# A change to a kernel

A Trainium2 kernel in Tile. Each change is traced through the code before it is run; then its result is given, and at the end why.

## The inputs

From the reference program:

~~~python
D_MODEL = 1024
BATCH = 1
SEQ = 1024
DEPTH = 2
N_MIXERS = 2
HEAD_DIM = 64
N_Q_HEADS = D_MODEL // HEAD_DIM
N_KV_HEADS = N_Q_HEADS // 4
GROUP = N_Q_HEADS // N_KV_HEADS
Q_DIM = N_Q_HEADS * HEAD_DIM
KV_DIM = N_KV_HEADS * HEAD_DIM
QKV_DIM = Q_DIM + 2 * KV_DIM
WINDOW = 128
BLOCK = 128
ROT_DIM = HEAD_DIM // 4
ROPE_THETA = 500000.0
NEG_INF = -1e30
HGRN_DK = 128
HGRN_HEADS = D_MODEL // HGRN_DK
HGRN_DV = D_MODEL // HGRN_HEADS
CHUNK = 64
D_FF = 4 * D_MODEL
NORM_EPS = 1e-5
N_ATTN_LAYERS = (DEPTH + N_MIXERS - 1) // N_MIXERS
N_HGRN_LAYERS = DEPTH // N_MIXERS
kernel_name = "hybrid_swa_sink_hgrn2_sqrelu"
_drawn_inputs = setup_inputs
def setup_inputs(seed: int = 0) -> dict:
    key = jax.random.key(seed)
    ks = jax.random.split(key, 16)
    f32 = jnp.float32
    def nrm(k, shape, scale):
        return jax.random.normal(k, shape, f32) * scale
    x = jax.random.normal(ks[0], (BATCH, SEQ, D_MODEL), f32)
    positions = jnp.broadcast_to(jnp.arange(SEQ, dtype=jnp.int32)[None, :], (BATCH, SEQ))
    return {
        "x": x,
        "positions": positions,
        "mix_norm": 1.0 + nrm(ks[1], (DEPTH, D_MODEL), 0.02),
        "mlp_norm": 1.0 + nrm(ks[2], (DEPTH, D_MODEL), 0.02),
        "final_norm": 1.0 + nrm(ks[3], (D_MODEL,), 0.02),
        "attn_w_qkv": nrm(ks[4], (N_ATTN_LAYERS, D_MODEL, QKV_DIM), D_MODEL ** -0.5),
        "attn_b_qkv": nrm(ks[5], (N_ATTN_LAYERS, QKV_DIM), 0.02),
        "attn_sinks": nrm(ks[6], (N_ATTN_LAYERS, N_Q_HEADS), 0.5),
        "attn_w_o": nrm(ks[7], (N_ATTN_LAYERS, Q_DIM, D_MODEL), Q_DIM ** -0.5),
        "hgrn_w_in": nrm(ks[8], (N_HGRN_LAYERS, D_MODEL, 4 * D_MODEL), D_MODEL ** -0.5),
        "hgrn_g_norm": 1.0 + nrm(ks[9], (N_HGRN_LAYERS, HGRN_HEADS * HGRN_DV), 0.02),
        "hgrn_w_o": nrm(ks[10], (N_HGRN_LAYERS, HGRN_HEADS * HGRN_DV, D_MODEL), D_MODEL ** -0.5),
        "hgrn_lower_bounds": nrm(ks[11], (DEPTH, HGRN_HEADS * HGRN_DK), 0.1),
        "mlp_w_up": nrm(ks[12], (DEPTH, D_MODEL, D_FF), D_MODEL ** -0.5),
        "mlp_w_down": nrm(ks[13], (DEPTH, D_FF, D_MODEL), D_FF ** -0.5),
    }
def setup_inputs(seed=0):
    import zlib
    import numpy as np
    out = dict(_drawn_inputs(seed))
    spreads = {}
    factors = {'mix_norm': 4.24,
     'final_norm': 8.943,
     'attn_sinks': 37.87,
     'hgrn_g_norm': 22.663,
     'hgrn_lower_bounds': 8.0,
     'mlp_norm': 5.717}
    for name, (base, spread) in spreads.items():
        noise = np.random.default_rng([zlib.crc32(name.encode()), seed]).standard_normal(out[name].shape)
        drawn = base * np.exp(spread * noise) if base else spread * noise
        out[name] = __import__('jax').numpy.asarray(drawn.astype(out[name].dtype))
    for name, factor in factors.items():
        out[name] = (out[name] * factor).astype(out[name].dtype)
    return out
~~~

## The kernel

This version passes the check below. Parts that the changes do not touch are left out, as marked.

~~~python
import heapq
from contextlib import ExitStack
import numpy as np
import concourse.bass as bass
import concourse.tile as tile
from concourse import mybir
from concourse.masks import make_identity
F32 = mybir.dt.float32
F32R = mybir.dt.float32r
I32 = mybir.dt.int32
AF = mybir.ActivationFunctionType
ALU = mybir.AluOpType
AX = mybir.AxisListType
P = 128
T = 1024
D = 1024
KT = D // P
NH = 2
TH = T // NH
FF = 4096
MT = FF // P
EPS = 1e-5
N_PAR = 8 * KT
NHQ = 16
NG = 4
HD = 64
ROT = 16
NBLK = T // P
BPH = NBLK // NH
NEG = -1e30
INV_FREQ = [float(v) for v in np.float32(500000.0) ** (-np.arange(0, ROT, 2, dtype=np.float32) / np.float32(ROT))]
MAGIC = 12582912.0
TWO_PI = (6.28125, 2029.0 / 2**20, 2 * np.pi - 6.28125 - 2029.0 / 2**20)
PI_DOWN = float(np.float32(3.1415925))
BUFS = {"a": 57, "t": 9, "m": 5, "x": 2, "s": 4, "sm": 8, "wr": 2, "wh": 5, "wl": 5, "p": 3, "q": 5}
CH = 64
LEVELS = 6
K_SPANS = ((-1, 3), (2, 6), (5, 8))
class View:
    def __init__(self, buf, steps=(), part=None):
        self.buf, self.steps, self.part = buf, steps, part
    def _then(self, *step):
        return View(self.buf, self.steps + (step,), self.part)
    def only(self, *parts):
        return View(self.buf, self.steps, parts)
    def __getitem__(self, key):
        return self._then("__getitem__", (key,), {})
    def bitcast(self, dt):
        return self._then("bitcast", (dt,), {})
    def unsqueeze(self, axis):
        return self._then("unsqueeze", (axis,), {})
    def to_broadcast(self, shape):
        return self._then("to_broadcast", (shape,), {})
    def rearrange(self, pattern, **kw):
        return self._then("rearrange", (pattern,), kw)
    def place(self):
        ap = self.buf.handle()
        for name, args, kw in self.steps:
            ap = getattr(ap, name)(*args, **kw)
        return ap
class Buf:
    def __init__(self, pool, bufs, shape, dtype, tag, name):
        self.pool, self.bufs, self.shape, self.dtype, self.tag, self.name = pool, bufs, shape, dtype, tag, name
        self.tile = None
        self.writer, self.readers = {}, {}
        self.uses = 0
        self.freed = 0.0
    def keys(self, part):
        return set(self.writer) | set(self.readers) if part is None else {*part, None}
    def conflicts(self, part, writes):
        for k in self.keys(part):
            if k in self.writer:
                yield self.writer[k]
            if writes:
                yield from self.readers.get(k, ())
    def note(self, op, part, writes):
        if not writes:
            for k in part or (None,):
                self.readers.setdefault(k, []).append(op)
        elif part is None:
            self.writer, self.readers = {None: op}, {}
        else:
            for k in part:
                self.writer[k], self.readers[k] = op, []
    def handle(self):
        if self.tile is None:
            self.tile = self.pool.tile(self.shape, self.dtype, tag=self.tag, name=self.name, bufs=self.bufs)
        return self.tile
def place(v):
    return v.place() if isinstance(v, View) else v
class Op:
    __slots__ = ("ways", "tail", "bufs", "first", "wait", "ready", "after", "rank", "engine")
LATENCY = 180.0
WEIGH = 1.0
LEAD = 100
EVACUATE = 100
PLAIN = 2
HK = KT // 2
class Schedule:
    def __init__(self):
        self.ops, self.tags, self.lead = [], {}, 0
    def tile(self, pool, bufs, shape, dtype, tag, name):
        return View(Buf(pool, bufs, shape, dtype, tag, name))
    def add(self, ways, outs, ins, tail=0.0):
        op = Op()
        op.ways, op.tail, op.engine = ways, tail, None
        lead = self.lead
        if any(isinstance(v, View) and v.buf.tag == "p" for v in ins):
            lead = max(lead, EVACUATE)
        op.rank, op.ready, op.after, op.first = (len(self.ops) - lead, len(self.ops)), 0.0, [], []
        before, op.bufs = set(), set()
        for views, writes in ((ins, False), (outs, True)):
            for v in views:
                if isinstance(v, View):
                    op.bufs.add(v.buf)
                    before.update(v.buf.conflicts(v.part, writes))
        for views, writes in ((ins, False), (outs, True)):
            for v in views:
                if isinstance(v, View):
                    v.buf.note(op, v.part, writes)
        before.discard(op)
        for b in op.bufs:
            if b.uses == 0:
                op.first.append(b)
                self.tags.setdefault((id(b.pool), b.tag), []).append(b)
            b.uses += 1
        op.wait = len(before) + len(op.first)
        for o in before:
            o.after.append(op)
        for b in op.first:
            b.opener = op
        self.ops.append(op)
    def order(self):
        free_at, pending, ready, done = {}, {}, {}, []
        slots, queue = {}, {}
        for key, bufs in self.tags.items():
            slots[key] = [0.0] * bufs[0].bufs
            queue[key] = list(reversed(bufs))
        def met(op, t):
            op.ready = max(op.ready, t)
            op.wait -= 1
            if op.wait == 0:
                for e in op.ways:
                    heapq.heappush(pending.setdefault(e, []), (op.ready, op.rank, op))
        def give(key):
            while queue[key] and slots[key]:
                met(queue[key].pop().opener, heapq.heappop(slots[key]))
        for op in self.ops:
            if op.wait == 0:
                for e in op.ways:
                    heapq.heappush(pending.setdefault(e, []), (0.0, op.rank, op))
        for key in self.tags:
            give(key)
        def better_elsewhere(op, e, t):
            waiting = sum(o.ways[e][1] for _, o in ready[e] if not o.engine and len(o.ways) == 1)
            for other, (_, cost) in op.ways.items():
                if other != e:
                    ahead = sum(o.ways[other][1] for r, o in ready.get(other, ()) if r < op.rank and not o.engine)
                    if max(t, free_at.get(other, 0.0)) + ahead + cost < t + op.ways[e][1] + WEIGH * waiting:
                        return True
            return False
        while True:
            best = None
            for e in set(pending) | set(ready):
                p, r = pending.setdefault(e, []), ready.setdefault(e, [])
                t = free_at.get(e, 0.0)
                while p and p[0][2].engine:
                    heapq.heappop(p)
                while r and r[0][1].engine:
                    heapq.heappop(r)
                if not r:
                    if not p:
                        continue
                    t = max(t, p[0][0])
                if best is None or t < best[0]:
                    best = (t, e)
            if best is None:
                break
            t, e = best
            p, r = pending[e], ready[e]
            while p and p[0][0] <= t:
                _, rank, op = heapq.heappop(p)
                heapq.heappush(r, (rank, op))
            left, op = [], None
            while r and op is None:
                rank, o = heapq.heappop(r)
                if o.engine:
                    continue
                if len(o.ways) > 1 and better_elsewhere(o, e, t):
                    left.append((rank, o))
                else:
                    op = o
            for x in left:
                heapq.heappush(r, x)
            if op is None:
                free_at[e] = t + 50.0
                continue
            op.engine, cost = e, op.ways[e][1]
            free_at[e] = t + cost
            end = t + cost + op.tail
            done.append(op)
            for o in op.after:
                met(o, end + (LATENCY if e not in o.ways else 0.0))
            for b in op.bufs:
                b.uses -= 1
                b.freed = max(b.freed, end)
                if b.uses == 0:
                    key = (id(b.pool), b.tag)
                    heapq.heappush(slots[key], b.freed + LATENCY)
                    give(key)
        assert len(done) == len(self.ops)
        return done
    def issue(self):
        for op in self.order():
            op.ways[op.engine][0]()
class Net:
    def __init__(self, ctx, tc, io):
        self.nc, self.io = tc.nc, io
        self.s = Schedule()
        self.n = 0
        self.x = None
        self.pool = ctx.enter_context(tc.tile_pool(name="sb", bufs=1))
        self.pp = ctx.enter_context(tc.tile_pool(name="ps", bufs=1, space=bass.MemoryType.PSUM))
        self.dram = ctx.enter_context(tc.tile_pool(name="dr", bufs=1, space=bass.MemoryType.DRAM))
        nc = self.nc
        self.par = self.const((P, N_PAR))
        self.dma(self.par, io["par"], 4 * P * N_PAR)
        self.ones = self.const((P, P))
        self.memset(self.ones, 1.0)
# ... lines 230 to 235 left out
        self.ident = self.const((P, P))
        self.op("Pool", nc.gpsimd.affine_select, [self.ident], [zero], 300,
                self.ident, zero, [[-1, P]], ALU.not_equal, 1.0, base=0, channel_multiplier=1)
    def tile(self, tag, bufs, shape, dt, pool=None):
        self.n += 1
        return self.s.tile(pool or self.pool, bufs, list(shape), dt, tag, f"{tag}{self.n}")
    def const(self, shape, dt=F32):
        return self.tile(f"c{self.n}", 1, shape, dt)
    def a(self, dt=F32, shape=(P, TH)):
        return self.tile("a", BUFS["a"], shape, dt)
    def t(self, dt=F32, shape=(P, TH), tag="t"):
        return self.tile(tag, BUFS[tag], shape, dt)
    def psum(self, tag="p"):
        return self.tile(tag, BUFS[tag], (P, TH), F32, self.pp)
    def op(self, engine, fn, outs, ins, cost, *args, tail=0.0, **kw):
        self.s.add({engine: self.call(fn, *args, **kw) + (cost,)}, outs, ins, tail)
    def call(self, fn, *args, **kw):
        def issue():
            fn(*[place(a) for a in args], **{k: place(v) for k, v in kw.items()})
        return (issue,)
    def dma(self, out, in_, nbytes):
        self.op("SP", self.nc.sync.dma_start, [out], [in_], max(650.0, nbytes / 360.0), out, in_, tail=2000.0)
    def memset(self, out, value, e="DVE"):
        self.op(e, self.engine(e).memset, [out], [], 300, out, value)
    def engine(self, e):
        return self.nc.gpsimd if e == "Pool" else self.nc.vector
    def act(self, out, in_, func, n=TH, bias=None, scale=1.0, accum=None):
        kw, cost = {}, 110 + n * 0.83
        if bias is not None:
            kw["bias"] = bias
            cost += 95
        if not isinstance(scale, float):
            cost += 95
        if accum is not None:
            kw["accum_out"] = accum
            cost += 95
        self.op("ACT", self.nc.scalar.activation, [out] + [accum] * (accum is not None), [in_, bias, scale], cost,
                out, in_, func, scale=scale, **kw)
    def copy(self, out, in_, n=TH, engines=("ACT",), psum=True):
        ways = {"ACT": self.call(self.nc.scalar.copy, out, in_) + (110 + n * 0.83,)}
        ways["DVE"] = self.call(self.nc.vector.tensor_copy, out, in_) + (70 + n * (1.04 if psum else 0.52),)
        self.s.add({e: ways[e] for e in engines}, [out], [in_])
    def tt(self, e, out, x, y, alu, n=TH):
        cost = {"DVE": 70 + n * 1.04, "Pool": 190 + n * 1.9}
        engines = ("DVE", "Pool") if e == "any" else (e,)
        ways = {e: self.call(self.engine(e).tensor_tensor, out, x, y, alu) + (cost[e],) for e in engines}
        self.s.add(ways, [out], [x, y])
    def stt(self, out, x, scalar, y, op0, op1, n=TH):
        self.op("DVE", self.nc.vector.scalar_tensor_tensor, [out], [x, scalar, y], 70 + n * 1.04,
                out, x, scalar, y, op0, op1)
    def ts(self, e, out, x, s1, s2, op0, op1=None, n=TH, psum=False):
        cost = 70 + n * (1.04 if psum else 0.52) if e == "DVE" else 190 + n * 0.8
        rest = () if op1 is None else (op1,)
        self.op(e, self.engine(e).tensor_scalar, [out], [x, s1, s2], cost, out, x, s1, s2, op0, *rest)
    def mm(self, out, lhsT, rhs, start, stop, n=TH, rate=1.0, **kw):
        self.op("PE", self.nc.tensor.matmul, [out], [lhsT, rhs], n * rate / 2.4, out, lhsT, rhs, start=start, stop=stop, **kw)
    def mm3(self, out, w, x, start, stop, n=TH, **kw):
        (wh, wl), (xh, xl) = w, x
        self.mm(out, wh, xh, start, False, n, **kw)
        self.mm(out, wh, xl, False, False, n, **kw)
        self.mm(out, wl, xh, False, stop, n, **kw)
    def transpose(self, out, in_):
        self.op("PE", self.nc.tensor.transpose, [out], [in_, self.ident], 60, out, in_, self.ident)
    def gain(self, which, kt):
        return self.par[:, which * KT + kt : which * KT + kt + 1]
    def weight(self, src, lo="any"):
        self.s.lead = LEAD
        raw = self.tile("wr", BUFS["wr"], (P, 1024), F32)
        self.dma(raw, src, 4 * P * 1024)
        hi = self.tile("wh", BUFS["wh"], (P, 1024), F32R)
        wl = self.tile("wl", BUFS["wl"], (P, 1024), F32R)
        self.copy(hi, raw, 1024, ("ACT", "DVE"), False)
        self.tt(lo, wl, raw, hi.bitcast(F32), ALU.subtract, 1024)
        self.s.lead = 0
        return hi, wl
    def split(self, src):
        hi, lo = self.a(F32R), self.a(F32R)
        self.copy(hi, src, TH, ("ACT", "DVE"), False)
        self.tt("any", lo, src, hi.bitcast(F32), ALU.subtract)
        return hi, lo
    def load_x(self, halves=range(NH)):
        self.x = self.x or [[None] * NH for _ in range(KT)]
        for hf in halves:
            for kt in range(KT):
                self.x[kt][hf] = self.a()
                self.dma(self.x[kt][hf], self.io["x"][hf, kt], 4 * P * TH)
    def sum_squares(self, tiles, n=TH):
        acc = None
        for x in tiles:
            sq = self.t()[:, :n]
            self.act(sq, x, AF.Square, n)
            if acc is not None:
                self.tt("any", acc, acc, sq, ALU.add, n)
            acc = sq if acc is None else acc
        return acc
    def token_rstd(self, acc, inner=1.0, outer=1.0, n=TH):
        ps = self.psum("q")
# ... lines 333 to 344 left out
    def spread(self, y, n=TH):
        d = self.t()
        for j in range(n // P):
            self.ts("DVE", d[:, j * P : j * P + P].only(j), self.ident, y[:, j : j + 1], None, ALU.mult, None, P)
        r = self.psum("q")[:, :n]
        self.mm(r, self.ones, d[:, :n], True, True, n, 4)
        return r
    def rstd(self, acc, inner=1.0, outer=1.0, n=TH):
        return self.spread(self.token_rstd(acc, inner, outer, n), n)
    def norm(self, which, hf):
        h = []
        r = self.rstd(self.sum_squares([self.x[kt][hf] for kt in range(KT)]))
        for kt in range(KT):
            y = self.t()
            self.stt(y, self.x[kt][hf], self.gain(which, kt), r, ALU.mult, ALU.mult)
            h.append(self.split(y))
        return h
    def scaled(self, which, hf):
        h = []
        for kt in range(KT):
            x, gain = self.x[kt][hf], self.gain(which, kt)
            hi, lo = self.a(F32R), self.a(F32R)
            self.act(hi, x, AF.Copy, scale=gain)
            self.stt(lo, x, gain, hi.bitcast(F32), ALU.mult, ALU.subtract)
            h.append((hi, lo))
        return h, self.token_rstd(self.sum_squares([self.x[kt][hf] for kt in range(KT)]))
    def square_relu(self, m, hf, c, psum):
        r = self.t()
        if psum:
            self.act(r, c, AF.Relu)
            self.stt(r, c, 0.0, r, ALU.max, ALU.mult)
        else:
            self.stt(r, c, 0.0, c, ALU.max, ALU.mult)
        self.hid[m, hf] = self.tile(f"d{self.n}", 1, (P, TH), F32, self.dram)
        self.dma(self.hid[m, hf], r, 4 * P * TH)
    def up(self, m, hf, b):
        if m not in self.w_up:
            self.w_up[m] = self.weight(self.io["up"][self.layer, m])
        hi, lo = self.w_up[m]
        ps = self.psum()
        for kt in range(KT):
            c = slice(kt * P, kt * P + P)
            self.mm3(ps, (hi[:, c], lo[:, c]), b[kt // HK, hf][kt % HK], kt == 0, kt == KT - 1)
        self.square_relu(m, hf, ps, True)
    def mlp_start(self, layer):
        self.layer, self.w_up, self.hid, self.b = layer, {}, {}, {}
        h = self.norm(2 + layer, 0)
        self.spill(0)
        self.b[0, 0], self.b[1, 0] = h[:HK], h[HK:]
    def combine(self):
        b = self.b
        h = self.norm(2 + self.layer, 1)
        self.spill(1)
        b[0, 1], b[1, 1] = h[:HK], h[HK:]
    def combos(self):
        b = self.b
        t = [[] for _ in range(4)]
        for j in range(HK):
            q = {}
            for at in ((0, 1), (0, 0), (1, 1), (1, 0)):
                q[at] = self.t()
                hi, lo = b[at][j]
                self.tt("any", q[at], hi.bitcast(F32), lo.bitcast(F32), ALU.add)
            t1, t2, t3, t4 = (self.t() for _ in range(4))
            self.tt("any", t1, q[0, 1], q[0, 0], ALU.subtract)
            self.tt("any", t2, q[1, 1], t1, ALU.subtract)
            self.tt("any", t3, q[1, 1], q[0, 1], ALU.subtract)
            self.tt("any", t4, q[1, 0], t2, ALU.subtract)
            for k, z in enumerate((t1, t2, t3, t4)):
                t[k].append(self.split(z))
        return t
    def pair(self, m, t):
        raw = [self.tile("wr", BUFS["wr"], (P, 1024), F32) for _ in range(2)]
        self.s.lead = LEAD
        for r, i in zip(raw, (m, m + MT // 2)):
            self.dma(r, self.io["up"][self.layer, i], 4 * P * 1024)
        a = {(i, k): raw[i][:, k * TH : k * TH + TH] for i in range(2) for k in range(2)}
        s1, s2, s3, s4 = (self.t(tag="m")[:, :TH] for _ in range(4))
        self.tt("any", s1, a[1, 0], a[1, 1], ALU.add)
        self.tt("any", s2, s1, a[0, 0], ALU.subtract)
        self.tt("any", s3, a[0, 0], a[1, 0], ALU.subtract)
        self.tt("any", s4, a[0, 1], s2, ALU.subtract)
        w = []
        for x, y in ((a[0, 0], s1), (a[0, 1], s2), (s4, s3), (a[1, 1], None)):
            hi, lo = (self.tile(tag, BUFS[tag], (P, 1024), F32R) for tag in ("wh", "wl"))
            for k, z in enumerate((x, y)):
                if z is not None:
                    c = slice(k * TH, k * TH + TH)
                    h, l = hi[:, c].only(k), lo[:, c].only(k)
                    self.copy(h, z, TH, ("ACT", "DVE"), False)
                    self.tt("any", l, z, h.bitcast(F32), ALU.subtract)
                    w.append((h, l))
        self.s.lead = 0
        a11, ws1, a12, ws2, ws4, ws3, a22 = w
        b = self.b
        def product(ps, w, x, start, stop):
            for j in range(HK):
                c = slice(j * P, j * P + P)
                more = {} if start else {"skip_group_check": True}
                self.mm3(ps, (w[0][:, c], w[1][:, c]), x[j], start and j == 0, stop and j == HK - 1, **more)
        def read(ps):
            z = self.t()
            self.copy(z, ps)
            return z
        main, side, own = self.psum("q"), self.psum("q"), self.psum()
        product(main, a11, b[0, 0], True, True)
        u1 = read(main)
        product(side, ws1, t[0], True, True)
        p5 = read(side)
        product(own, a12, b[1, 0], True, True)
        product(main, ws2, t[1], False, True)
        u2 = read(main)
        product(side, ws4, b[1, 1], False, True)
        product(main, ws3, t[2], False, True)
        u3 = read(main)
        product(main, a22, t[3], False, True)
        self.tt("DVE", u1, own, u1, ALU.add)
        self.square_relu(m, 0, u1, False)
        self.tt("DVE", u2, side, u2, ALU.add)
        self.square_relu(m, 1, u2, False)
        self.tt("any", p5, p5, u3, ALU.add)
        self.square_relu(m + MT // 2, 1, p5, False)
        self.square_relu(m + MT // 2, 0, main, True)
    def mlp(self, cuts):
        plain = [m + i for m in range(PLAIN) for i in (0, MT // 2)]
        for hf in range(NH):
            for m in plain:
                self.up(m, hf, self.b)
            if not hf:
                self.combine()
        t = self.combos()
        for m in range(PLAIN, MT // 2):
            self.pair(m, t)
        NB = MT // 4
        for blk in range(NB):
            ks = [2 * blk + i + j for i in range(2) for j in (0, MT // 2)]
            h = {}
            for hf in range(NH):
                for k in ks:
                    z = self.t()
                    self.dma(z, self.hid[k, hf], 4 * P * TH)
                    h[k, hf] = self.split(z)
            if blk < NB - 1:
                for mp in range(KT // 2):
                    w = self.weight(self.io["down"][self.layer, blk, mp])
                    for hf in range(NH):
                        for i in range(2):
                            self.down(2 * mp + i, hf, w, i, [h[k, hf] for k in ks], slice(0, TH), blk == 0)
                continue
            ws = [self.weight(self.io["down"][self.layer, blk, mp]) for mp in range(KT // 2)]
            for hf in range(NH):
                for tokens in cuts[hf]:
                    for m in range(KT):
                        self.down(m, hf, ws[m // 2], m % 2, [h[k, hf] for k in ks], tokens, False)
                    yield hf, tokens
    def down(self, m, hf, w, i, h, tokens, first):
        n = tokens.stop - tokens.start
        ps = self.psum()[:, :n]
        for k, (xh, xl) in enumerate(h):
            c = slice((4 * i + k) * P, (4 * i + k + 1) * P)
            self.mm3(ps, (w[0][:, c], w[1][:, c]), (xh[:, tokens], xl[:, tokens]), k == 0, k == len(h) - 1, n)
        x = self.x[m][hf]
        if first:
            x = self.t(tag="x")
            self.dma(x, self.x[m][hf], 4 * P * TH)
            self.x[m][hf] = self.a()
        self.tt("DVE", self.x[m][hf][:, tokens].only(tokens.start), ps, x[:, tokens].only(tokens.start), ALU.add, n)
    def rope_tables(self):
        shape = (P, NBLK, ROT // 2)
        pos = self.const((P, NBLK), I32)
        self.dma(pos, self.io["pos"], 4 * P * NBLK)
        posf = self.const((P, NBLK))
        self.op("DVE", self.nc.vector.tensor_copy, [posf], [pos], 100, posf, pos)
        ang = self.const(shape)
        for j, f in enumerate(INV_FREQ):
            self.ts("DVE", ang[:, :, j], posf, f, None, ALU.mult, None, NBLK)
        self.trig = []
        for shift in (0.25, 0.0):
            turns, r = self.const(shape), self.const(shape)
            n = NBLK * ROT // 2
            self.ts("DVE", turns, ang, float(0.5 / np.pi), shift, ALU.mult, ALU.add, n)
            self.ts("DVE", turns, turns, MAGIC, MAGIC, ALU.add, ALU.subtract, n)
            self.stt(r, turns, -TWO_PI[0], ang, ALU.mult, ALU.add, n)
            self.stt(r, turns, -TWO_PI[1], r, ALU.mult, ALU.add, n)
            self.stt(r, turns, -TWO_PI[2], r, ALU.mult, ALU.add, n)
            if shift:
                self.ts("DVE", r, r, float(np.pi / 2), None, ALU.add, None, n)
            self.ts("DVE", r, r, PI_DOWN, -PI_DOWN, ALU.min, ALU.max, n)
            self.act(r, r, AF.Sin, n)
            self.trig.append(r)
    def attention_constants(self):
        self.rope_tables()
        self.sink = self.const((P, NHQ))
        self.dma(self.sink, self.io["sinks"].partition_broadcast(P), 4 * P * NHQ)
        self.bias = []
        for cg in range(3):
            b = self.a()
            self.dma(b, self.io["bqkv"][cg].partition_broadcast(P), 4 * P * TH)
            self.bias.append(b)
        diff = self.const((P, P), I32)
        self.op("Pool", self.nc.gpsimd.iota, [diff], [], 300, diff, pattern=[[1, P]], base=0, channel_multiplier=-1)
        self.prev_mask = self.const((P, P), I32)
        self.ts("DVE", self.prev_mask, diff, 0, None, ALU.is_gt, None, P)
# ... lines 548 to 552 left out
    def rope(self, x, heads, n):
        half = ROT // 2
        v = x.rearrange("p (h d) -> p h d", d=HD)[:, :, :ROT].rearrange("p h (a r) -> p h a r", a=2)
        prod = []
        for tab in self.trig:
            y = self.t(F32, (P, 8, 2, half), "s")[:, :heads]
            tb = tab[:, n].unsqueeze(1).unsqueeze(1).to_broadcast([P, heads, 2, half])
            self.tt("any", y, v, tb, ALU.mult, heads * ROT)
            prod.append(y)
        yc, ys = prod
        self.tt("any", v[:, :, 0], yc[:, :, 0], ys[:, :, 1], ALU.subtract, heads * half)
        self.tt("any", v[:, :, 1], yc[:, :, 1], ys[:, :, 0], ALU.add, heads * half)
    def k_tiles(self, i):
        if self.ks[i] is None:
            self.ks[i] = [self.a(F32R) for _ in range(NG)]
            self.kl[i] = [self.a(F32R) for _ in range(NG // 2)]
            if K_SPANS[i][0] < 0:
                for z in self.ks[i] + self.kl[i]:
                    self.memset(z[:, :P].bitcast(F32).only(-1), 0.0, "Pool")
        return self.ks[i], self.kl[i]
    def rows(self, g):
        lo, hi = slice(0, HD), slice(HD, P)
        return (hi, lo) if g % 2 else (lo, hi)
    def qkv(self, hf, h, r):
        for cg in range(3):
            w = [self.weight(self.io["wqkv"][cg, c]) for c in range(4)]
            for n in range(hf * BPH, hf * BPH + BPH):
                tok = slice((n % BPH) * P, (n % BPH) * P + P)
# ... lines 581 to 594 left out
    def keys_values(self, n, ps, r):
        W = NG * HD
# ... lines 597 to 606 left out
        for i, (first, end) in enumerate(K_SPANS):
# ... lines 608 to 643 left out
        r, _ = self.rows(g)
        ks, kl = self.ks[i][g].only(n - 1, n), self.kl[i][g // 2].only(n - 1, n)
# ... lines 646 to 659 left out
        self.op("DVE", self.nc.vector.tensor_reduce, [mx], [m], 610, mx, m[:, :, : P + 1], AX.X, ALU.max, negate=True)
# ... lines 661 to 668 left out
        parts = []
        for mask, first in ((self.own_t, 0), (self.prev_t, 1)):
# ... lines 671 to 681 left out
    def o_proj(self, hf, out):
        a = [self.split(out[g, j]) for g in range(NG) for j in range(2)]
        for m in range(KT):
# ... lines 685 to 693 left out
            yield
    def attention(self, layer):
        self.v, self.ks, self.kl = [], [None] * 3, [None] * 3
        self.q = [[None] * 2 for _ in range(NBLK)]
# ... lines 698 to 777 left out
    def recurrence(self, hf, e, gates, v, y, total):
# ... lines 779 to 785 left out
        tot, at = f, 0
        for lg in range(-1, LEVELS):
            H = 1 << max(lg, 0)
# ... lines 789 to 811 left out
        tot, at = self.double(CH, q, k, tot, tots, at)
# ... lines 813 to 823 left out
        before = [self.state[e] if hf else None]
# ... lines 825 to 841 left out
        else:
            total.append(self.a())
            self.ts("Pool", total[0], sq, 1.0, None, ALU.mult)
        self.stt(g, o, self.gain(5, e), g, ALU.mult, ALU.mult)
        y.append(self.split(g))
    def double(self, H, q, k, tot, tots, at):
        n = TH // (2 * H)
        qv, kv = (z.rearrange("p (n a h) -> p n a h", a=2, h=H) for z in (q, k))
        tv = tot.rearrange("p (n a) -> p n a", a=2)
        first, second = (tv[:, :, a : a + 1].to_broadcast([P, n, H]) for a in range(2))
        self.tt("any", qv[:, :, 1], qv[:, :, 1], first, ALU.mult, TH // 2)
        self.tt("any", kv[:, :, 0], kv[:, :, 0], second, ALU.mult, TH // 2)
        new = tots[:, at : at + n].only(H)
        self.tt("DVE", new, tv[:, :, 0], tv[:, :, 1], ALU.mult, n)
        return new, at + n
    def hgrn_out(self, hf, y, total):
        r = self.t()
        self.copy(r, self.rstd(total[0], 0.25, 0.25))
        for m in range(KT):
            hi, lo = self.weight(self.io["wg"][m])
            x = self.t(tag="x")
            self.dma(x, self.x[m][hf], 4 * P * TH)
            ps = self.psum()
            for kt in range(KT):
                c = slice(kt * P, kt * P + P)
                self.mm3(ps, (hi[:, c], lo[:, c]), y[kt], kt == 0, kt == KT - 1)
            z = self.t()
            self.tt("DVE", z, ps, r, ALU.mult)
            self.x[m][hf] = self.a()
            self.tt("any", self.x[m][hf], x, z, ALU.add)
    def spill(self, hf):
        for kt in range(KT):
            x, self.x[kt][hf] = self.x[kt][hf], self.tile(f"d{self.n}", 1, (P, TH), F32, self.dram)
            self.dma(self.x[kt][hf], x, 4 * P * TH)
    def hgrn(self, layer, h0):
        self.hgrn_constants()
        h = [h0, None]
        self.spill(0)
        ys = []
        for hf in range(NH):
            v = self.i_proj(h[hf])
            if not hf:
                h[1] = self.norm(layer, 1)
                self.spill(1)
            y, total = [], []
            for e in range(KT):
                self.recurrence(hf, e, self.gates(e, h[hf]), v, y, total)
            ys.append((y, total))
        self.hgrn_out(0, *ys[0])
        self.mlp_start(layer)
        self.hgrn_out(1, *ys[1])
    def final(self, hf, tokens=slice(0, TH)):
        n = tokens.stop - tokens.start
        xs = [self.x[kt][hf][:, tokens].only(tokens.start) for kt in range(KT)]
        r = self.rstd(self.sum_squares(xs, n), n=n)
        for kt in range(KT):
            y = self.t()[:, :n]
            self.stt(y, xs[kt], self.gain(4, kt), r, ALU.mult, ALU.mult, n)
            self.dma(self.io["out"][hf, kt, :, tokens], y, 4 * P * n)
def run(pieces):
    for _ in pieces:
        pass
def interleave(main, other, n_main, n_other):
    done = 0
    for k, _ in enumerate(main):
        while done * n_main < (k + 1) * n_other and next(other, run) is not run:
            done += 1
    run(other)
def layout(i):
    f = np.ascontiguousarray
    col = lambda v: v.reshape(-1, P).T
    par = np.concatenate(
        [col(i["mix_norm"]), col(i["mlp_norm"]), col(i["final_norm"]), col(i["hgrn_g_norm"])], axis=1
    )
    win = i["hgrn_w_in"][0].reshape(D, 4, D)
    lb = i["hgrn_lower_bounds"]
    bq, wq = i["attn_b_qkv"][0], i["attn_w_qkv"][0]
    heads = np.arange(D).reshape(2, 2, 4, HD).transpose(0, 2, 1, 3).ravel()
    cols = np.concatenate([np.arange(D, D + 2 * NG * HD), heads])
    rows = [
        (4 * g + 2 * r + j) * HD + d for g in range(NG) for j in range(2) for r in range(2) for d in range(HD)
    ]
    wo = i["attn_w_o"][0][np.array(rows)]
    return {
        "x": f(i["x"][0].reshape(NH, TH, KT, P).transpose(0, 2, 3, 1)),
        "par": f(np.concatenate([par, col(lb)], axis=1)),
        "pos": f(i["positions"][0].reshape(NBLK, P).T),
        "sinks": f(i["attn_sinks"][0]),
        "bqkv": f(bq[cols].reshape(3, TH)),
        "wqkv": f(wq[:, cols].reshape(4, 2, P, 3, TH).transpose(3, 0, 2, 1, 4).reshape(3, 4, P, 2 * TH)),
        "wo": f(wo.reshape(KT, P, KT, P).transpose(2, 1, 0, 3).reshape(KT, P, KT * P)),
        "win": f(win[:, [0, 1, 3]].reshape(KT, P, 3, KT, P).transpose(2, 3, 1, 0, 4).reshape(3, KT, P, D)),
        "wi": f(win[:, 2].reshape(4, 2, P, 2, TH).transpose(3, 0, 2, 1, 4).reshape(2, 4, P, 2 * TH)),
        "wg": f(i["hgrn_w_o"][0].reshape(KT, P, KT, P).transpose(2, 1, 0, 3).reshape(KT, P, D)),
        "up": f(i["mlp_w_up"].reshape(2, KT, P, MT, P).transpose(0, 3, 2, 1, 4).reshape(2, MT, P, KT * P)),
        "down": f(
            i["mlp_w_down"].reshape(2, 2, MT // 4, 2, P, KT // 2, 2, P)
            .transpose(0, 2, 5, 4, 6, 3, 1, 7)
            .reshape(2, MT // 4, KT // 2, P, 8 * P)
        ),
    }
def build(arrays, phases):
    import concourse.bacc as bacc
    nc = bacc.Bacc("TRN2", target_bir_lowering=False, num_devices=1)
    io = {
        k: nc.dram_tensor(f"in_{k}", a.shape, mybir.dt.from_np(a.dtype), kind="ExternalInput").ap()
        for k, a in arrays.items()
    }
    io["out"] = nc.dram_tensor("out", (NH, KT, P, TH), F32, kind="ExternalOutput").ap()
    with tile.TileContext(nc) as tc, ExitStack() as ctx:
        net = Net(ctx, tc, io)
        phases(net)
        net.s.issue()
    return nc
def network(net):
    whole, cut = [slice(0, TH)], [slice(0, TH // 2), slice(TH // 2, TH)]
    h = None
    net.attention(0)
    for hf, _ in net.mlp([whole, whole]):
        h = h or net.norm(1, 0)
    net.hgrn(1, h)
    for hf, tokens in net.mlp([whole, cut]):
        net.final(hf, tokens)
def kernel(**inputs):
    from concourse.bass_utils import run_bass_kernel_spmd
    arrays = layout({k: np.asarray(v) for k, v in inputs.items()})
    nc = build(arrays, network)
    r = run_bass_kernel_spmd(nc, [{f"in_{k}": a for k, a in arrays.items()}], core_ids=[0])
    out = r.results[0]["out"]
    return np.ascontiguousarray(out.transpose(0, 3, 1, 2)).reshape(1, T, D)
~~~

## The check

Each version is built for the chip and then run in the instruction-level simulator with its race detector on. The run must end, and the outputs must be finite and agree with the reference within bounds. A version can fail by a data race, a semaphore race, a deadlock, NaN or inf, wrong values, a read of memory that it has not written, or a refusal by the build. The simulator fills memory that was never written with NaN and refuses most reads of bytes that still belong to an earlier tile. Tile gives a tile its slot at its first write; tiles of one tag take their slots in the order in which the code first writes them, while other ready work may be reordered; a deadlock over slots is found when the kernel is built.

## Change 1, to the kernel above

~~~diff
--- before.py
+++ after.py
@@ -63,7 +63,7 @@
         self.pool, self.bufs, self.shape, self.dtype, self.tag, self.name = pool, bufs, shape, dtype, tag, name
         self.tile = None
         self.writer, self.readers = {}, {}
-        self.uses = 0
+        self.uses, self.users = 0, []
         self.freed = 0.0
     def keys(self, part):
         return set(self.writer) | set(self.readers) if part is None else {*part, None}
@@ -84,12 +84,14 @@
                 self.writer[k], self.readers[k] = op, []
     def handle(self):
         if self.tile is None:
-            self.tile = self.pool.tile(self.shape, self.dtype, tag=self.tag, name=self.name, bufs=self.bufs)
+            tag = f"{self.tag}_{self.slot}"
+            self.tile = self.pool.tile(self.shape, self.dtype, tag=tag, name=self.name, bufs=1)
         return self.tile
 def place(v):
     return v.place() if isinstance(v, View) else v
 class Op:
     __slots__ = ("ways", "tail", "bufs", "first", "wait", "ready", "after", "rank", "engine")
+ENGINES = ("SP", "PE", "ACT", "DVE", "Pool")
 LATENCY = 180.0
 WEIGH = 1.0
 LEAD = 100
@@ -108,33 +110,33 @@
         if any(isinstance(v, View) and v.buf.tag == "p" for v in ins):
             lead = max(lead, EVACUATE)
         op.rank, op.ready, op.after, op.first = (len(self.ops) - lead, len(self.ops)), 0.0, [], []
-        before, op.bufs = set(), set()
+        before, bufs = set(), {}
         for views, writes in ((ins, False), (outs, True)):
             for v in views:
                 if isinstance(v, View):
-                    op.bufs.add(v.buf)
+                    bufs[v.buf] = None
                     before.update(v.buf.conflicts(v.part, writes))
         for views, writes in ((ins, False), (outs, True)):
             for v in views:
                 if isinstance(v, View):
                     v.buf.note(op, v.part, writes)
         before.discard(op)
+        op.bufs = list(bufs)
         for b in op.bufs:
             if b.uses == 0:
                 op.first.append(b)
                 self.tags.setdefault((id(b.pool), b.tag), []).append(b)
             b.uses += 1
-        op.wait = len(before) + len(op.first)
+            b.users.append(op)
+        op.wait = len(before) + len(op.bufs)
         for o in before:
             o.after.append(op)
-        for b in op.first:
-            b.opener = op
         self.ops.append(op)
     def order(self):
         free_at, pending, ready, done = {}, {}, {}, []
         slots, queue = {}, {}
         for key, bufs in self.tags.items():
-            slots[key] = [0.0] * bufs[0].bufs
+            slots[key] = [(0.0, k) for k in range(bufs[0].bufs)]
             queue[key] = list(reversed(bufs))
         def met(op, t):
             op.ready = max(op.ready, t)
@@ -144,7 +146,10 @@
                     heapq.heappush(pending.setdefault(e, []), (op.ready, op.rank, op))
         def give(key):
             while queue[key] and slots[key]:
-                met(queue[key].pop().opener, heapq.heappop(slots[key]))
+                b = queue[key].pop()
+                t, b.slot = heapq.heappop(slots[key])
+                for op in b.users:
+                    met(op, t)
         for op in self.ops:
             if op.wait == 0:
                 for e in op.ways:
@@ -161,7 +166,7 @@
             return False
         while True:
             best = None
-            for e in set(pending) | set(ready):
+            for e in ENGINES:
                 p, r = pending.setdefault(e, []), ready.setdefault(e, [])
                 t = free_at.get(e, 0.0)
                 while p and p[0][2].engine:
@@ -206,7 +211,7 @@
                 b.freed = max(b.freed, end)
                 if b.uses == 0:
                     key = (id(b.pool), b.tag)
-                    heapq.heappush(slots[key], b.freed + LATENCY)
+                    heapq.heappush(slots[key], (b.freed + LATENCY, b.slot))
                     give(key)
         assert len(done) == len(self.ops)
         return done
@@ -475,40 +480,116 @@
         t = self.combos()
         for m in range(PLAIN, MT // 2):
             self.pair(m, t)
-        NB = MT // 4
-        for blk in range(NB):
-            ks = [2 * blk + i + j for i in range(2) for j in (0, MT // 2)]
-            h = {}
-            for hf in range(NH):
-                for k in ks:
+        last = MT // 2 - 2
+        stagger(self.down_pairs(last), 3)
+        h = {}
+        for hf in range(NH):
+            for p in (last, last + 1):
+                for k in range(2):
                     z = self.t()
-                    self.dma(z, self.hid[k, hf], 4 * P * TH)
-                    h[k, hf] = self.split(z)
-            if blk < NB - 1:
-                for mp in range(KT // 2):
-                    w = self.weight(self.io["down"][self.layer, blk, mp])
-                    for hf in range(NH):
-                        for i in range(2):
-                            self.down(2 * mp + i, hf, w, i, [h[k, hf] for k in ks], slice(0, TH), blk == 0)
-                continue
-            ws = [self.weight(self.io["down"][self.layer, blk, mp]) for mp in range(KT // 2)]
-            for hf in range(NH):
-                for tokens in cuts[hf]:
-                    for m in range(KT):
-                        self.down(m, hf, ws[m // 2], m % 2, [h[k, hf] for k in ks], tokens, False)
-                    yield hf, tokens
-    def down(self, m, hf, w, i, h, tokens, first):
+                    self.dma(z, self.hid[p + k * MT // 2, hf], 4 * P * TH)
+                    h[k, hf, p - last] = self.split(z)
+        ws = [self.weight(self.io["down"][self.layer, mp, :, last * TH :]) for mp in range(HK)]
+        for hf in range(NH):
+            for tokens in cuts[hf]:
+                for m in range(KT):
+                    self.down(m, hf, ws[m % HK], m // HK, h, tokens)
+                yield hf, tokens
+    def down_pairs(self, n):
+        x = {}
+        for p in range(n):
+            x[p] = self.quarters(p)
+            for m in range(HK):
+                if (m < HK // 2) == p % 2:
+                    yield self.down_pair(m, x, range(max(p - 1, 0), p + 1), p < 2)
+        for m in range(HK // 2, HK):
+            yield self.down_pair(m, x, range(n - 1, n), False)
+    def quarters(self, p):
+        q = {}
+        for at in ((0, 0), (0, 1), (1, 1), (1, 0)):
+            q[at] = self.t()
+            self.dma(q[at], self.hid[p + at[0] * MT // 2, at[1]], 4 * P * TH)
+        t1, t2, t3, t4 = (self.t() for _ in range(4))
+        x = {1: self.split(q[0, 0])}
+        self.tt("any", t1, q[0, 1], q[0, 0], ALU.subtract)
+        x[5] = self.split(t1)
+        x[2] = self.split(q[1, 0])
+        self.tt("any", t2, q[1, 1], t1, ALU.subtract)
+        x[6] = self.split(t2)
+        self.tt("any", t3, q[1, 1], q[0, 1], ALU.subtract)
+        x[7] = self.split(t3)
+        x[3] = self.split(q[1, 1])
+        self.tt("any", t4, q[1, 0], t2, ALU.subtract)
+        x[4] = self.split(t4)
+        return x
+    def down_pair(self, m, x, ps, first):
+        n = len(ps)
+        Q = n * P
+        self.s.lead = LEAD
+        raw = self.tile("wr", BUFS["wr"], (P, 1024), F32)[:, : 4 * Q]
+        self.dma(raw, self.io["down"][self.layer, m, :, ps[0] * TH : ps[-1] * TH + TH], 16 * P * Q)
+        raw = raw.rearrange("r (p a c) -> r p a c", a=4, c=P)
+        a11, a12, a22, a21 = (raw[:, :, k] for k in range(4))
+        sa, sb = (self.t(tag="m")[:, : 2 * Q].rearrange("r (s p c) -> r s p c", s=2, c=P) for _ in range(2))
+        s1, s2, s3, s4 = (z[:, k].only(k) for z in (sa, sb) for k in range(2))
+        self.tt("any", s1, a21, a22, ALU.add, Q)
+        self.tt("any", s2, s1, a11, ALU.subtract, Q)
+        self.tt("any", s3, a11, a21, ALU.subtract, Q)
+        self.tt("any", s4, a12, s2, ALU.subtract, Q)
+        w = {}
+        for names in ((1, 2, 4), (5, 6, 7, 3)):
+            hi, lo = (self.tile(tag, BUFS[tag], (P, 1024), F32R) for tag in ("wh", "wl"))
+            if len(names) == 3:
+                parts = [(raw[:, :, :3], *(z[:, : 3 * Q].rearrange("r (p a c) -> r p a c", a=3, c=P) for z in (hi, lo)))]
+                for a, name in enumerate(names):
+                    w[name] = [[z[:, (3 * p + a) * P : (3 * p + a + 1) * P].only(0) for z in (hi, lo)] for p in range(n)]
+            else:
+                parts = [(z, *(y[:, 2 * Q * k : 2 * Q * k + 2 * Q].rearrange("r (s p c) -> r s p c", s=2, c=P) for y in (hi, lo)))
+                         for k, z in enumerate((sa, sb))]
+                for a, name in enumerate(names):
+                    w[name] = [[z[:, (n * a + p) * P : (n * a + p + 1) * P].only(a // 2) for z in (hi, lo)] for p in range(n)]
+            for k, (z, h, l) in enumerate(parts):
+                size = (3 if len(names) == 3 else 2) * Q
+                self.copy(h.only(k), z, size, ("ACT", "DVE"), False)
+                self.tt("any", l.only(k), z, h.only(k).bitcast(F32), ALU.subtract, size)
+        self.s.lead = 0
+        if first:
+            for i in (m, m + HK):
+                for hf in range(NH):
+                    z, self.x[i][hf] = self.x[i][hf], self.a()
+                    self.dma(self.x[i][hf], z, 4 * P * TH)
+        def product(out, name, start, *to):
+            more = {} if start else {"skip_group_check": True}
+            for k, p in enumerate(ps):
+                self.mm3(out, w[name][k], x[p][name], start and k == 0, k == n - 1, **more)
+            self.s.lead = EVACUATE
+            for i, hf in to:
+                y = self.x[m + i * HK][hf]
+                self.tt("DVE", y, out, y, ALU.add)
+            self.s.lead = 0
+        main, side, own = self.psum("q"), self.psum("q"), self.psum()
+        for bank, name, start, to in (
+            (main, 1, True, [(0, 0)]),
+            (side, 5, True, [(1, 1)]),
+            (main, 6, False, [(0, 1)]),
+            (own, 2, True, [(0, 0)]),
+            (main, 7, False, [(1, 1)]),
+            (side, 3, False, [(0, 1)]),
+            (main, 4, False, [(1, 0)]),
+        ):
+            product(bank, name, start, *to)
+            yield
+    def down(self, m, hf, w, i, h, tokens):
         n = tokens.stop - tokens.start
-        ps = self.psum()[:, :n]
-        for k, (xh, xl) in enumerate(h):
-            c = slice((4 * i + k) * P, (4 * i + k + 1) * P)
-            self.mm3(ps, (w[0][:, c], w[1][:, c]), (xh[:, tokens], xl[:, tokens]), k == 0, k == len(h) - 1, n)
-        x = self.x[m][hf]
-        if first:
-            x = self.t(tag="x")
-            self.dma(x, self.x[m][hf], 4 * P * TH)
-            self.x[m][hf] = self.a()
-        self.tt("DVE", self.x[m][hf][:, tokens].only(tokens.start), ps, x[:, tokens].only(tokens.start), ALU.add, n)
+        out = self.psum()[:, :n]
+        quarter = {(0, 0): 0, (0, 1): 1, (1, 1): 2, (1, 0): 3}
+        ks = [(k, p) for p in range(2) for k in range(2)]
+        for k, p in ks:
+            c = slice((4 * p + quarter[i, k]) * P, (4 * p + quarter[i, k] + 1) * P)
+            xh, xl = h[k, hf, p]
+            self.mm3(out, (w[0][:, c], w[1][:, c]), (xh[:, tokens], xl[:, tokens]), (k, p) == ks[0], (k, p) == ks[-1], n)
+        x = self.x[m][hf][:, tokens].only(tokens.start)
+        self.tt("DVE", x, out, x, ALU.add, n)
     def rope_tables(self):
         shape = (P, NBLK, ROT // 2)
         pos = self.const((P, NBLK), I32)
@@ -907,6 +988,15 @@
         while done * n_main < (k + 1) * n_other and next(other, run) is not run:
             done += 1
     run(other)
+def stagger(units, n):
+    before = iter(())
+    for unit in units:
+        for _ in range(n):
+            next(before, None)
+            next(unit, None)
+        run(before)
+        before = unit
+    run(before)
 def layout(i):
     f = np.ascontiguousarray
     col = lambda v: v.reshape(-1, P).T
@@ -935,9 +1025,10 @@
         "wg": f(i["hgrn_w_o"][0].reshape(KT, P, KT, P).transpose(2, 1, 0, 3).reshape(KT, P, D)),
         "up": f(i["mlp_w_up"].reshape(2, KT, P, MT, P).transpose(0, 3, 2, 1, 4).reshape(2, MT, P, KT * P)),
         "down": f(
-            i["mlp_w_down"].reshape(2, 2, MT // 4, 2, P, KT // 2, 2, P)
-            .transpose(0, 2, 5, 4, 6, 3, 1, 7)
-            .reshape(2, MT // 4, KT // 2, P, 8 * P)
+            i["mlp_w_down"].reshape(2, 2, MT // 2, P, 2, HK, P)
+            .transpose(0, 5, 3, 2, 4, 1, 6)
+            .reshape(2, HK, P, MT // 2, 4, P)[:, :, :, :, [0, 1, 3, 2]]
+            .reshape(2, HK, P, MT // 2 * TH)
         ),
     }
 def build(arrays, phases):
@@ -951,7 +1042,8 @@
     with tile.TileContext(nc) as tc, ExitStack() as ctx:
         net = Net(ctx, tc, io)
         phases(net)
-        net.s.issue()
+        with tc.manual_schedule():
+            net.s.issue()
     return nc
 def network(net):
     whole, cut = [slice(0, TH)], [slice(0, TH // 2), slice(TH // 2, TH)]
~~~

### Trace

1. The diff, in order.
- `Buf`: gains `users`. `handle` makes tag `f"{tag}_{slot}"` with `bufs=1`.
- `Schedule.add`: `op.bufs` becomes an ordered list, and `op.wait` counts every buffer.
- `order`: slots become `(time, index)`, `give` sets `b.slot` and meets every user, and engines come from `ENGINES`.
- `mlp`: the down projection becomes `down_pairs`, `quarters` and `down_pair`. It touches tags a, t, m, wr, wh, wl, q and p, the DRAM `hid` and the spilled x.
- `down` is rewritten for the last two p values; `stagger` is new.
- The `down` array gets a new layout.
- `issue` runs under `tc.manual_schedule()`.

2. Does each wait count reach zero exactly once? `op.wait = len(before) + len(op.bufs)`. `before` is a set, and each predecessor appends the op once to `after`. `bufs` is a dict, so each buffer occurs once, and `b.users.append(op)` runs once per pair. `give` pops each buffer once and calls `met(op, t)` for each user. The terms match one for one. The users loop also holds a second part-writer (`.only(1)`) until the slot exists.

3. Can a physical slot serve two live tiles? A slot returns only when `b.uses == 0`, at which point every user is already in `done`. The next owner's users are met after that push, so they come later in `done` and in issue order. With one tile per tag at a time, Tile sees old accessors before the new first write. This also gives a global order in which every wait points backwards, so in-order engines cannot wait in a cycle. Tag names such as `a_3` and `c7_0` stay distinct, and total slots are unchanged: q 5 plus p 3 is 8 banks of 2 KiB.

4. Can slots run out in `order`? Slots go in first-use order. The earliest unissued op always proceeds if the live tiles in code order fit each tag, so those are counted.
- Units: p=0 gives m=2,3 over {0}; p=1 gives m=0,1 over {0,1}; p=2 gives m=2,3 over {1,2}; p=13 gives m=0,1 over {12,13}; the tail gives m=2,3 over {13}. Every m covers 0 to 13 once.
- Tag a: `quarters` makes 7 pairs, 14 tiles. Pulling the unit that starts p=2 happens after three steps of the previous unit (m=1 over {0,1}), so names 1, 5, 6 of x[0] are finished and 8 of its tiles remain. Live: 8 + 14 + 14 + 16 residual = 52 of 57. At p=3 the same 52 holds, with x[1] partly used. The last block has 16 + 16, plus 16 for `norm(1, 0)` in the first layer: 48.
- Tag t: four q and four t, 8 of 9. Tag m: sa and sb, 2 of 5, as both are consumed before the first yield.
- wh and wl: two per unit, two units overlapping, 4 of 5. The last block also holds 4. wr: one of 2.
- q: main and side of two units, 4 of 5. `own` lives only in step 4, one of 3 in p.
All counts fit; `run(before)` ends the old unit before the next one is pulled.

5. Does the host layout match the reads? `reshape(2, 2, MT // 2, P, 2, HK, P)` is layer, k, p, r, i, m, c. The transpose gives layer, m, r, p, i, k, c. Index `[0, 1, 3, 2]` on a = 2i+k orders (0,0), (0,1), (1,1), (1,0). `down_pair` names these `a11, a12, a22, a21`, and `quarter` agrees. A hidden row is k·2048 + p·128 + r, which is `hid[p + k * MT // 2, hf]`; output tile is m + 4i, which is `m + i * HK`. A two-p slice is 1024 columns; the final slice 7168:8192 is 1024 too.

6. Are the weight pieces addressed right? For n=2, Q=256. Names 1, 2, 4 fill 768 columns as (p a c), read at `(3 * p + a) * P`. Names 5, 6, 7, 3 fill 1024: half k starts at 512k, inside it (s p c), so a=2k+s, p lies at (2a+p)·128, the quoted `(n * a + p) * P`. The part `a // 2` equals the k used by the copy, so matmuls depend on the right writer. For n=1 the offsets are a·128. The `sa` read with part None collects both writers through `keys(None)`. Operands have at most three free dims and SBUF inputs, legal for ACT, DVE and Pool.

7. Is the algebra right? t2 = B22−B12+B11, t3 = B22−B12, t4 = B21−t2; s2 = A21+A22−A11, s3 = A11−A21, s4 = A12−s2. Main holds M1, then +M6, +M7, +M4; side holds M5, then +M3.
- C11 = M1 + M2, both sent to (0,0).
- C12 gets M1+M6 and M5+M3.
- C22 gets M5 and M1+M6+M7.
- C21 gets M1+M6+M7+M4.
These are Winograd's four sums. Each p range adds again to the residual, so partial ranges sum correctly.

8. Does reopening a PSUM group keep the partial sum? `start and k == 0` sets the clearing flag only at the first matmul of a bank's first product. The Trainium skill's PSUM page says a matmul without that flag adds where the bit is set, clearing covers one bank, and a synchronised mid-group read is allowed. Each tile is a full bank, so the overlapped unit cannot clear it. The DVE read enters `readers`, and the next matmul's whole-tile write waits for it, so reader and writer do not overlap in the bank.

9. Are residual and hidden bytes written first? `first` (p < 2) loads x[m] and x[m+4], both halves, once for every m, from DRAM tiles written by `spill(0)` and `spill(1)`; the latter runs in `combine` before any pair. `hid` gets m = 0, 1, 16, 17 from `up` and the rest from `pair`, before `quarters` in code order, and both are `View`s, so the read depends on the write. Final `down` writes parts `tokens.start`, whose conflicts include key None.

10. Does extra rounding matter? The new sums are fp32 with hi and lo splits, the scheme already in `pair`; cancellation costs a few fp32 roundings. The bounds are not printed.

11. The issue order handed to `tc.manual_schedule()` is topological. Left-out bodies such as `attend` pass through the same `add`; nothing printed there conflicts.

12. No fault was found. The riskiest access is main read by DVE between reopened groups while another unit runs; the whole-tile `note` on each matmul and the per-unit bank close it. Remaining doubt is rounding and the scheduling mode. The forecast is a pass.

Verdict before the run: it passes the check (chance of passing: 84 in 100).

### Result

The version passed the check.

## Why change 1 passed

A near version deadlocked:

~~~text
DeadlockException: Deadlock detected!
Tile wh969_3805 (needed by I-3806, InstTensorCopy from kernel.py::257) is waiting for a slot of tag 'wh_0' of pool 'sb' (bufs=1); all of that tag's slots are held by wh816_3642.
Tile wh971_3811 (needed by I-3812, InstTensorCopy from kernel.py::257) is waiting for a slot of tag 'wh_1' of pool 'sb' (bufs=1); all of that tag's slots are held by wh822_3677.
Tile p836_3882 (needed by I-3883, InstMatmult from kernel.py::257) is waiting for a slot of tag 'p_1' of pool 'ps' (bufs=1); all of that tag's slots are held by p818_3770.
If the tiles on a line above must be live at the same time, raise bufs= for their tag or give some of them another tag.
[cut]
~~~

From that version to this one:

~~~diff
--- before.py
+++ after.py
@@ -64,5 +64,5 @@
         self.tile = None
         self.writer, self.readers = {}, {}
-        self.uses = 0
+        self.uses, self.users = 0, []
         self.freed = 0.0
     def keys(self, part):
@@ -92,4 +92,5 @@
 class Op:
     __slots__ = ("ways", "tail", "bufs", "first", "wait", "ready", "after", "rank", "engine")
+ENGINES = ("SP", "PE", "ACT", "DVE", "Pool")
 LATENCY = 180.0
 WEIGH = 1.0
@@ -110,9 +111,9 @@
             lead = max(lead, EVACUATE)
         op.rank, op.ready, op.after, op.first = (len(self.ops) - lead, len(self.ops)), 0.0, [], []
-        before, op.bufs = set(), set()
+        before, bufs = set(), {}
         for views, writes in ((ins, False), (outs, True)):
             for v in views:
                 if isinstance(v, View):
-                    op.bufs.add(v.buf)
+                    bufs[v.buf] = None
                     before.update(v.buf.conflicts(v.part, writes))
         for views, writes in ((ins, False), (outs, True)):
@@ -121,4 +122,5 @@
                     v.buf.note(op, v.part, writes)
         before.discard(op)
+        op.bufs = list(bufs)
         for b in op.bufs:
             if b.uses == 0:
@@ -126,9 +128,8 @@
                 self.tags.setdefault((id(b.pool), b.tag), []).append(b)
             b.uses += 1
-        op.wait = len(before) + len(op.first)
+            b.users.append(op)
+        op.wait = len(before) + len(op.bufs)
         for o in before:
             o.after.append(op)
-        for b in op.first:
-            b.opener = op
         self.ops.append(op)
     def order(self):
@@ -148,5 +149,6 @@
                 b = queue[key].pop()
                 t, b.slot = heapq.heappop(slots[key])
-                met(b.opener, t)
+                for op in b.users:
+                    met(op, t)
         for op in self.ops:
             if op.wait == 0:
@@ -165,5 +167,5 @@
         while True:
             best = None
-            for e in set(pending) | set(ready):
+            for e in ENGINES:
                 p, r = pending.setdefault(e, []), ready.setdefault(e, [])
                 t = free_at.get(e, 0.0)
~~~

The riskiest place is a part write that does not open its tile. `conflicts` looks only at its own part and `None`, so the `.only(1)` copy into a `wh` tile does not depend on the `.only(0)` copy that opened it.

In the near version `op.wait = len(before) + len(op.first)` and `met(b.opener, t)` made only the opener wait for a slot. `order()` could place another part's copy before the slot's previous owner had finished. `issue` runs after `order()` ends, so `b.slot` was set by then. `handle` made the tile early, on a slot whose holder still had users further down the fixed order.

The message fits: copies into `wh969_3805` and `wh971_3811` wait for `wh_0` and `wh_1`, held by `wh816_3642` and `wh822_3677`. The `p836_3882` line is likely downstream. The message names no part.

The deciding rule comes from the code: `b.users.append(op)`, `len(op.bufs)` and `for op in b.users: met(op, t)` put every user after the previous owner's last use.

The first kernel also had the opener-only wait. What likely protected it is a shared tag with interchangeable slots and no `manual_schedule`; not run separately.

On a chip. No chip run of this version is shown, and a pass in the simulator leaves that open.

The trace in hindsight. The forecast was right. Steps 2 and 3 decided it: every user waits for its slot, and a slot returns only when `b.uses == 0`, so the next owner's users come later in `done`. Step 2 named the second part-writer, the kind of op that the near version left free. The peaks recompute: 52 of 57 for a, 4 of 5 for wh, wl and q. Step 4 overcounts twice, without harm. `quarters` makes eight t tiles, but in code order at most five are live, because `q[0, 0]` is last read when `t1` is made and the others end in the same way. `norm(1, 0)` runs after the first half's eight h tiles are spent, so a holds 40 there, not 48. Step 12 ranked the reopened `main` bank above the slot order. Step 11 rested on a guess about `manual_schedule`, and step 10 on unprinted bounds; the result settles both for this check and input.

To carry over. When a scheduler fixes the issue order and names each tile's slot, check that every user of a tile waits for that slot, including writers of a separate part that do not depend on the first write.
